# A change to a kernel

A Trainium2 kernel in raw Bass. Each change is traced through the code before it is run; then its result is given, and at the end why.

## The inputs

From the reference program:

~~~python
D_MODEL = 1024
BATCH = 1
SEQ = 256
DEPTH = 1
MEM_LEN = 256
NORM_EPS = 1e-6
SSD_HEAD_DIM = 64
SSD_HEADS = D_MODEL // SSD_HEAD_DIM
SSD_INNER = SSD_HEADS * SSD_HEAD_DIM
SSD_GROUPS = 4
SSD_HEADS_PER_GROUP = SSD_HEADS // SSD_GROUPS
SSD_STATE = 128
SSD_CONV = 4
SSD_CHUNK = 128
SSD_CONV_CH = SSD_INNER + 2 * SSD_GROUPS * SSD_STATE
FOX_HEAD_DIM = 128
FOX_HEADS = D_MODEL // FOX_HEAD_DIM
FOX_INNER = FOX_HEADS * FOX_HEAD_DIM
Q_BLOCK = 128
N_BRANCH = 2
IN_SPLITS = (SSD_INNER, SSD_CONV_CH, SSD_HEADS, FOX_INNER, FOX_INNER, FOX_INNER, FOX_HEADS, N_BRANCH * D_MODEL)
IN_COLS = sum(IN_SPLITS)
X_HEADS = 4
X_HEAD_DIM = D_MODEL // X_HEADS
N_EXPERTS = 32
TOP_K = 4
D_EXPERT = D_MODEL
SWIGLU_ALPHA = 1.702
SWIGLU_LIMIT = 7.0
EXPERT_BLOCK = 128
kernel_name = 'hybrid_ssd_fox_moe_layer'
~~~

The reference program's inputs, by name, type and shape:

~~~text
x: float32 [1, 256, 1024]
mem: float32 [1, 256, 1024]
norm_mix_g: float32 [1, 1024]
w_in: float32 [1, 1024, 8216]
conv_w: float32 [1, 4, 2048]
conv_b: float32 [1, 2048]
dt_bias: float32 [1, 16]
a_log: float32 [1, 16]
d_skip: float32 [1, 16]
ssd_norm_g: float32 [1, 1024]
w_ssd_branch: float32 [1, 1024, 1024]
b_forget: float32 [1, 8]
w_fox_branch: float32 [1, 1024, 1024]
b_gates: float32 [1, 2, 1024]
w_out: float32 [1, 1024, 1024]
norm_cross_g: float32 [1, 1024]
norm_mem_g: float32 [1, 1024]
w_cross_q: float32 [1, 1024, 1024]
w_cross_kv: float32 [1, 1024, 2048]
w_cross_o: float32 [1, 1024, 1024]
norm_ffn_g: float32 [1, 1024]
w_router: float32 [1, 1024, 32]
b_router: float32 [1, 32]
w_expert_in: float32 [1, 32, 1024, 2048]
b_expert_in: float32 [1, 32, 2048]
w_expert_out: float32 [1, 32, 1024, 1024]
b_expert_out: float32 [1, 32, 1024]
norm_final_g: float32 [1024]
~~~

## The kernel

This version passes the check below. Parts that the changes do not touch are left out, as marked.

~~~python
from contextlib import ExitStack
import numpy as np
import concourse.bass as bass
from concourse import mybir
D = 1024
S = 256
P = 128
KT = D // P
TB = S // P
SSD_H, SSD_P = 16, 64
SSD_G = 4
FOX_H = 8
# ... lines 13 to 15 left out
SLOTS = 64
# ... lines 17 to 32 left out
def layer_program(nc, x, mem, norm_mix_g, w_in, conv_w, conv_b, dt_bias, a_log, d_skip, ssd_norm_g,
# ... lines 34 to 41 left out
    def add(name, w, col0, *numbers):
# ... lines 43 to 67 left out
    SPLIT = {"u": 0, "yssd": 4, "mu": 8, "merged": 12, "u2": 16}
# ... lines 69 to 72 left out
    PJ = 3
    with ExitStack() as ctx:
        def sb(name, shape, dt=f32):
            return ctx.enter_context(nc.sbuf_tensor(name, shape, dt))
        def sem(name):
            return ctx.enter_context(nc.semaphore(name))
        PAGE = 2048
        arena = sb("arena", [P, 25 * PAGE])
        arena_at = nc.sbuf_base - 4 * 25 * PAGE
        def page(n, count=PAGE, at=0):
            return arena[:, n * PAGE + at:n * PAGE + at + count]
# ... lines 84 to 87 left out
        xin = tiles(page(0), TB)
# ... lines 89 to 107 left out
        raw_w = [w_raw[:, j, :, :] for j in range(2)]
        w_hi = rounded("w_hi", 12, [P, 4, KT, P])
        w_lo = rounded("w_lo", 10, [P, 4, KT, P])
        splits = {}
        for name, first in (("A", 16), ("B", 18), ("C", 8)):
            splits[name] = [rounded(f"{name}_{part}", first + j, [P, KT, S]) for j, part in enumerate(("hi", "lo"))]
        A_, B_, C_ = splits["A"], splits["B"], splits["C"]
        muT = tiles(page(20), KT)
        sq = tiles(page(21), KT)
        hT = tiles(page(22), KT)
        xtok = tiles(page(22), TB)
        uT = tiles(page(23), KT)
        def w_at(at, n):
            return page(12, n, at)
        xgs, xgT, glu, sig, lin, actT, ys = (w_at(512 * j, 512) for j in range(7))
        sgT, sg = w_at(3584, 256), w_at(3840, 256)
        outsb = tiles(page(1), TB)
# ... lines 125 to 132 left out
        prow = late[:, 1024:1152]
        prow2 = late[0:16, 1152:1280]
        raw, sp, af = (tiles(late[:, at:at + 48], TB) for at in (1280, 1328, 1376))
        dt = tiles(late[:, 1424:1456], TB)
        alog, dall = late[:, 1456:1472], late[:, 1472:1488]
        dsk, bdf = late[:, 1488:1496], late[:, 1496:1520]
        W_AT = (0, 2, 4, 6, 8, 10, 14, 16, 18, 20, 23)
        prow3 = late[0:2, 1536:2048]
        b1raw = tiles(page(1), 2)
        gfin = sb("gfin", [P, D])[:, :]
        b1p = sb("b1p", [P, 2, 512], f32r)
        halves = sb("halves", [P, P])
        selb = sb("selb", [P, P], f32r)
        pe1x = sb("pe1x", [P, NI])
        ident = sb("ident", [P, P])
        tri = sb("tri", [P, 384])
        c_d = sb("c_d", [P, 1])
# ... lines 150 to 155 stand in the diff
        st = sb("st", [P, TB])
        gst = sb("gst", [P, TB, SSD_G])
        mx = sb("mx", [P, 2, 2])
        warm = st[:, 0:1]
        rsum = sb("rsum", [P, 2, 2])
        rinv = sb("rinv", [P, 2, 2])
# ... lines 162 to 170 left out
        def table(n, rows=P):
            at = [next(table_at) for _ in range(n)][0]
# ... lines 173 to 188 left out
        further = slice(NE, NI)
        sel = wrt[:, 0:4, :].rearrange("p k n -> p (k n)")
        i8 = sb("i8", [P, TB, 8], u32)
        smal = sb("smal", [P, TB, 4])
        ec = sb("ec", [NE, 8])
        meta = sb("meta", [1, NI + 1], i32)
# ... lines 195 to 207 stand in the diff
        squared = sem("squared")
        sq_summed = sem("sq_summed")
        ms_psum, ms_root, st_ready, ms_rows, normed, normed_tiles = (sem("ms_psum"), sem("ms_root"), sem("st_ready"),
                                                       sem("ms_rows"), sem("normed"), sem("normed_tiles"))
# ... lines 212 to 228 left out
        x_psum, x_max, x_exp, x_norm = sem("x_psum"), sem("x_max"), sem("x_exp"), sem("x_norm")
        xpt_psum, xpt_copied, xo_psum, ox_hi, ox_lo = (sem("xpt_psum"), sem("xpt_copied"),
# ... lines 231 to 238 stand in the diff
        table_ready, item_psum, item_ready, meta_ready = (
            sem("table_ready"), sem("item_psum"), sem("item_ready"), sem("meta_ready"))
# ... lines 241 to 249 left out
        xg_psum, xg_copied, xgt_psum, xgt_ready = (sem("xg_psum"), sem("xg_copied"),
                                                   sem("xgt_psum"), sem("xgt_ready"))
# ... lines 252 to 258 stand in the diff
            last = CHUNKS * (NE - 2)
            if n < last:
# ... lines 261 to 297 left out
        def _(sp_):
            for half in range(2):
                cols = slice(512 * half, 512 * (half + 1))
                sp_.dma_start(xin[:, :, cols], x[0][:, cols].rearrange("(b p) d -> p b d", p=P)).then_inc(ld_xs[half], 16)
            def load(u):
                if u >= 2:
                    sp_.wait_ge(w_lo_ready, 2 * (u - 1))
                sp_.dma_start(raw_w[u % 2], units[u][2].rearrange("(k p) n -> p k n", p=P)).then_inc(w_loaded[u % 2], 16)
            def piece(m, k):
                n, h, cols = m // 2, m % 2, slice(PAGE * k, PAGE * (k + 1))
# ... lines 308 to 313 stand in the diff
            sp_.dma_start(bdf[:, 0:16], dt_bias[0].partition_broadcast(P)).then_inc(ld_small, 16)
# ... lines 315 to 321 stand in the diff
                if u == unit("fox", 1):
                    sp_.wait_ge(f_psum, FOX_H)
                    for g in range(4):
                        sp_.dma_start(b1raw[32 * g:32 * (g + 1), :, :], b_ein[0].rearrange("e (b j) -> e b j", b=2)).then_inc(ld_b1, 16)
            sp_.wait_ge(a_lo_ready, SPLIT["merged"] + 4)
            sp_.wait_ge(b1_ready, 2)
            ahead = [(0, 0), (0, 1), (1, 0), (1, 1), (2, 0), (2, 1), (10, 0), (10, 1)]
            for u in range(unit("out", 3), unit("cv", 1)):
                load(u)
                if ahead:
                    if ahead[0] == (10, 0):
                        sp_.wait_ge(a_lo_ready, SPLIT["u2"] + 4)
                    piece(*ahead.pop(0))
            load(unit("cv", 1))
            sp_.wait_ge(w_done, 2 * unit("cq", 3) + 2)
# ... lines 337 to 353 left out
            sp_.wait_ge(w_done, 2 * (NU - 1))
            piece(5, 0)
            sp_.wait_ge(w_done, 2 * NU)
# ... lines 357 to 359 left out
            sp_.wait_ge(ms_psum, 2)
            piece(9, 1)
            sp_.dma_start(gfin, norm_final_g.partition_broadcast(P)).then_inc(ld_g, 16)
            owner = {e_slot(m // 2, m % 2): m for m in range(11)}
            for n in range(CHUNKS, CHUNKS * NE):
                for h in range(2):
# ... lines 366 to 378 left out
                    if n >= PIECES:
                        for k in range(2):
                            cols = slice(PAGE * k, PAGE * (k + 1))
                            sp_.dma_start(e_half(n, h)[:, cols], e_source(n, h)[:, cols]).then_inc(last_loaded[n - PIECES][2 * h + k], 16)
# ... lines 383 to 396 left out
                    for s in range(CHUNKS):
                        whole(sp_, e, s, s)
# ... lines 399 to 405 stand in the diff
        def _(pool):
            done = [0]
# ... lines 408 to 411 left out
            nc.gpsimd.memset(ident[:, :], 0.0).then_inc(pool_chain, 1)
# ... lines 413 to 416 left out
            nc.gpsimd.affine_select(out=ident[:, :], in_=ident[:, :], compare_op=ALU.not_equal, fill=1.0,
                                    base=0, pattern=[[-1, P]], channel_multiplier=1).then_inc(consts, 1)
            nc.gpsimd.memset(c_d[:, :], 1.0 / D).then_inc(consts, 1)
            nc.gpsimd.memset(eps[:, :], EPS).then_inc(consts, 1)
            for at in (0, 256):
                nc.gpsimd.affine_select(out=tri[:, at:at + P], in_=tri[:, at:at + P], compare_op=ALU.is_ge,
                                        fill=0.0, base=0, pattern=[[1, P]], channel_multiplier=-1).then_inc(consts, 1)
                nc.gpsimd.affine_select(out=fmask[:, at:at + P], in_=fmask[:, at:at + P], compare_op=ALU.is_ge,
                                        fill=MASKED, base=0, pattern=[[-1, P]], channel_multiplier=1).then_inc(consts, 1)
            nc.gpsimd.memset(c_g[:, :], 1.0 / 256).then_inc(consts, 1)
            nc.gpsimd.memset(c_s[:, :], -float(SLOTS)).then_inc(consts, 1)
            link(nc.gpsimd.iota(iotai[:, :, :], pattern=[[0, 2], [1, NI]], base=0, channel_multiplier=0))
            nc.gpsimd.tensor_copy(iota[:, :, :], iotai[:, :, :]).then_inc(consts, 1)
            link(nc.gpsimd.iota(rowi[:, :], pattern=[[0, 1]], base=0, channel_multiplier=1))
            nc.gpsimd.tensor_copy(rowf[:, :], rowi[:, :]).then_inc(consts, 1)
            nc.gpsimd.memset(xb[:, :, 0:4], 0.0).then_inc(consts, 1)
            pool.wait_ge(consts, 12)
            link(nc.gpsimd.memset(halves[:, :], 0.0))
            for h in range(2):
                rows = slice(64 * h, 64 * (h + 1))
                link(nc.gpsimd.memset(halves[rows, rows], 1.0))
            nc.gpsimd.tensor_scalar(islot[:, :, :], iota[:, :, :], -NO_SLOT, None, ALU.add).then_inc(pool_chain, 1)
            for b in range(2):
                nc.gpsimd.tensor_scalar(ifurther[:, b, :], iota[0:NE, 0, :], float(b - NE), None, ALU.add).then_inc(pool_chain, 1)
            for b in range(MAX_EXTRA):
# ... lines 442 to 453 stand in the diff
                                    ALU.mult).then_inc(wrt_ready, 1)
            pool.wait_ge(cb_ready, SSD_G)
            def group_squares(g):
                pool.wait_ge(gsq, 2 * g + 2)
                nc.gpsimd.tensor_tensor(sq[:, 2 * g, :], sq[:, 2 * g, :], sq[:, 2 * g + 1, :], ALU.add).then_inc(gsq_summed, 1)
            for h in range(SSD_H):
# ... lines 460 to 462 left out
                nc.gpsimd.tensor_tensor(dm[h % 4], dm[h % 4], cbm[:, h // 4, :], ALU.mult).then_inc(s_mt, 1)
            group_squares(3)
            for n in range(2):
# ... lines 466 to 468 left out
                nc.gpsimd.tensor_tensor(sq[:, 0, :], sq[:, 0, :], sq[:, 1, :], ALU.add).then_inc(sq_summed, 1)
            pool.wait_ge(w_done, 2 * NU)
# ... lines 471 to 473 left out
        def _(pe):
            mm = nc.tensor.matmul
            idn = ident[:, :]
            def transposes(src, n):
# ... lines 478 to 483 stand in the diff
                        for tb in range(TB):
                            at = (c % 2) * S + tb * P
                            last = nc.tensor.transpose(ps[:, 4 + j, at:at + P], src[:, tb, c * P:(c + 1) * P], idn)
                    last.then_inc(tr_psum, 1)
            def mean_squares(squares, count, summed=0):
                for c in range(KT):
# ... lines 490 to 493 left out
                    elif c % 2 == 0:
                        pe.wait_ge(squares, count + c // 2 + 1)
# ... lines 496 to 498 left out
                last.then_inc(ms_psum, 1)
            def inverse_rows(n):
                pe.wait_ge(st_ready, n + 1)
                for tb in range(TB):
                    last = mm(ps[:, 3, tb * P:(tb + 1) * P], st[:, tb:tb + 1].to_broadcast([P, P]), idn,
                              start=True, stop=True)
                last.then_inc(ms_rows, 1)
            def project(name, n, act, ready=None, between=None):
                u = unit(name, n)
                a_hi, a_lo = act
                if u >= PJ:
                    on_act, count = drained(u - PJ)
                    pe.wait_ge(act_drained if on_act else dve_drained, count)
                def tile_ready(k):
                    if ready and k % ready[2] == 0:
                        pe.wait_ge(ready[0], ready[1] + k // ready[2] + 1)
                for j in range(2):
                    o = ps[:, u % PJ, j * 256:(j + 1) * 256]
                    if name in BY_TOKEN:
                        pe.wait_ge(w_lo_ready, 2 * u + 2)
                        slots, rows = slice(2 * (u % 2), 2 * (u % 2) + 2), slice(j * P, (j + 1) * P)
                        for k in range(KT):
                            wh, wl = w_hi[:, slots, k, :], w_lo[:, slots, k, :]
                            mm(o, a_hi[:, k, rows], wh, start=(k == 0), stop=False)
                            mm(o, a_hi[:, k, rows], wl, start=False, stop=False)
                            last = mm(o, a_lo[:, k, rows], wh, start=False, stop=(k == KT - 1))
                    else:
                        pe.wait_ge(w_lo_ready, 2 * u + j + 1)
                        s = (2 * u + j) % 4
                        for k in range(KT):
                            if j == 0:
                                tile_ready(k)
                            mm(o, w_hi[:, s, k, :], a_hi[:, k, :], start=(k == 0), stop=False)
                            mm(o, w_hi[:, s, k, :], a_lo[:, k, :], start=False, stop=False)
                            last = mm(o, w_lo[:, s, k, :], a_hi[:, k, :], start=False, stop=(k == KT - 1))
                        if j == 0:
                            last.then_inc(w_done, 1)
                            if between:
                                between()
# ... lines 538 to 552 stand in the diff
                project("xbc", n, A_)
            project("xbc", 4, A_)
            pe.wait_ge(normed, 1)
# ... lines 556 to 562 stand in the diff
                for k in range(KT):
                    last = mm(ps[:, 5, 32 * tb:32 * tb + 24], uT[:, k, tb * P:(tb + 1) * P], wdf[:, k, :],
                              start=(k == 0), stop=(k == KT - 1))
            last.then_inc(df_psum, 1)
            project("z", 0, A_)
            project("z", 1, A_)
            pe.wait_ge(df_raw, 1)
            for j in range(4):
                tb, half = j // 2, j % 2
                pe.wait_ge(xc_ready, 4 * (half + 1))
# ... lines 573 to 577 left out
            pe.wait_ge(consts, 11)
# ... lines 579 to 617 left out
            on_act, count = drained(unit("k", 3))
# ... lines 619 to 632 left out
            for g in range(SSD_G):
                for tb in range(TB):
                    at = (g % 2) * S + tb * P
# ... lines 636 to 674 left out
            for h in range(X_H + 1):
# ... lines 676 to 687 left out
                if h >= 1:
                    pe.wait_ge(x_norm, 2 * h)
                    for m in range(TB):
                        for b in range(TB):
                            at = m * S + b * P
# ... lines 693 to 736 left out
            def keep_clock(bank, n):
                for _ in range(n):
                    mm(ps[:, bank, 0:S], idn, tri[:, 0:S], start=True, stop=True)
            project("co", 3, A_)
            pair(2)
            pe.wait_ge(dve_drained, drained(unit("co", 3))[1])
            logits(3).then_inc(lg_psum, 1)
# ... lines 744 to 750 stand in the diff
            mm(ps[:, 0, NE:2 * NE], tri[:, 0:P], msk[:, 1, :], start=False, stop=True).then_inc(pos_psum, 1)
            mm(ps[0:NE, 3, 0:1], msk[:, 0, :], tri[:, P:P + 1], start=True, stop=False)
            mm(ps[0:NE, 3, 0:1], msk[:, 1, :], tri[:, P:P + 1], start=False, stop=True).then_inc(cnt_psum, 1)
            keep_clock(2, 1)
# ... lines 755 to 777 left out
            def gather(i1):
                pe.wait_ge(sel_ready, 2 * i1)
                for tb in range(TB):
                    for half in range(2):
                        last = mm(ps[64 * half:64 * (half + 1), 2, :], sel[:, 64 * tb:64 * (tb + 1)],
# ... lines 783 to 791 stand in the diff
                    for half in range(2):
                        rows = slice(64 * half, 64 * (half + 1))
                        last = mm(ps[:, 4 + 2 * tb + half, :], sgT[rows, tb * P:(tb + 1) * P], ys[rows, :],
# ... lines 795 to 798 left out
            def bias(b):
                mm(ps[:, b, :], selb[:, :], b1p[:, b, :], start=True, stop=False, skip_group_check=True)
# ... lines 801 to 816 stand in the diff
                        for c in range(2):
                            for b in range(2):
                                for half in range(2):
                                    columns = w[:, 2048 * c + b * DE:2048 * c + (b + 1) * DE].rearrange("p (q a m) -> p q a m", a=2, m=4)
                                    last = mm(ps[64 * half:64 * (half + 1), b, :], xg_cols[:, 2 * h + c, s, :],
# ... lines 822 to 861 left out
            def out_pass(cols, bank, w, h, c):
                for half in range(2):
                    at = D * c + 512 * half
# ... lines 865 to 925 left out
            first = looped // 5
# ... lines 927 to 951 left out
        def _(act):
            A = nc.scalar.activation
# ... lines 954 to 957 left out
                act.wait_ge(act_chain, done[0])
            def squares(n, src):
# ... lines 960 to 966 stand in the diff
                if n < 2:
                    A(st[:, :], smal[:, :, 2], ACT.Sqrt, scale=1.0 / D, bias=eps[:, :]).then_inc(ms_root, 1)
                else:
                    A(st[:, :], ps[:, 3, 508:508 + TB], ACT.Sqrt, bias=eps[:, :]).then_inc(ms_root, 1)
# ... lines 971 to 986 stand in the diff
                    A(xc[:, c, :], xc[:, c, :], ACT.Silu, bias=prm[:, CB + c:CB + c + 1]).then_inc(xc_ready, 1)
            def step(name, n):
                split_weights(unit(name, n) + 1)
                drain(name, n)
            def drain(name, n):
# ... lines 992 to 994 left out
                act.wait_ge(w_done, 2 * u + 2)
                bank = ps[:, u % PJ, :]
# ... lines 997 to 1003 left out
                elif name == "cq":
                    ins = A(qx[:, 2 * n:2 * n + 2, :], two, ACT.Copy, scale=X_SCALE)
                else:
                    for j in range(2):
                        c = 2 * n + j
# ... lines 1009 to 1032 stand in the diff
                if n == 1:
                    act.wait_ge(ld_mem, 16)
                    act.wait_ge(ms_root, 1)
                    squares(1, memin)
# ... lines 1037 to 1042 stand in the diff
                    silu(n - 2)
            split_weights(unit("z", 1))
# ... lines 1045 to 1059 left out
            for n, (first, last, to) in enumerate(((0, 4, head_sums[:, 0:4, :]), (4, SSD_H, head_sums[:, 4:SSD_H, :]),
                                                   (SSD_H, SSD_H + FOX_H, fox_sums))):
                act.dma_start(to, sums[first:last, :].partition_broadcast(P)).then_inc(sums_in[n], 16)
            drain("z", 3)
            for h in range(SSD_H + 3):
# ... lines 1065 to 1069 left out
                if h >= 3 and h % 2 == 1:
                    c = (h - 3) // 2
                    act.wait_ge(gated, c + 1)
                    A(sq[:, c, :], zs[:, c, :], ACT.Square).then_inc(gsq, 1)
            def exps(h):
                act.wait_ge(f_score, 4 * h + 4)
                t = ft[h % 2]
                A(t[:, 0:P], t[:, 0:P], ACT.Exp, bias=mx[:, h % 2, 0:1], accum_out=rsum[:, h % 2, 0:1]).then_inc(f_exp, 1)
                A(t[:, P:384], t[:, P:384], ACT.Exp, bias=mx[:, h % 2, 1:2], accum_out=rsum[:, h % 2, 1:2]).then_inc(f_exp, 1)
# ... lines 1079 to 1122 left out
            def pair_square(name, n):
                act.wait_ge(dve_drained, drained(unit(name, n))[1])
                A(sq[:, 2 * n:2 * n + 2, :], hT[:, 2 * n:2 * n + 2, :], ACT.Square).then_inc(squared, 1)
# ... lines 1126 to 1137 left out
            for h in range(X_H + 1):
                y = h - 1
                if h < X_H:
# ... lines 1141 to 1143 left out
                    for b in range(TB):
                        A(xp[h % 2][:, S * b:S * (b + 1)], ps[:, 6 + h % 2, S * b:S * (b + 1)], ACT.Exp,
                          bias=mx[:, h % 2, b:b + 1], accum_out=rsum[:, h % 2, b:b + 1]).then_inc(x_exp, 1)
                if h >= 1:
# ... lines 1148 to 1150 left out
                    A(xPT, ps[:, 3, :], ACT.Copy).then_inc(xpt_copied, 1)
                if h < X_H:
                    step("cv", h)
                if h >= 1:
                    act.wait_ge(xo_psum, y + 1)
                    A(A_[0][:, 2 * y:2 * y + 2, :].rearrange("p a b -> p (a b)"), ps[:, 4 + y % 2, :], ACT.Copy).then_inc(ox_hi, 1)
# ... lines 1157 to 1162 left out
            def tokens(tb):
                for half in range(2):
                    act.wait_ge(tok_psum, 2 * half + 2)
                    A(xtok[:, tb, 512 * half:512 * (half + 1)], ps[:, 4 + 2 * tb + half, :], ACT.Copy,
                      scale=st[:, tb:tb + 1]).then_inc(tok_ready, 1)
            act.wait_ge(st_ready, 4)
            tokens(0)
            tokens(1)
            act.wait_ge(top_ready, 1)
            for tb in range(TB):
                A(em[:, tb, :], lg[:, tb, :], ACT.Exp, bias=smal[:, tb, 0:1]).then_inc(ex_ready, 1)
# ... lines 1174 to 1180 stand in the diff
                act.wait_ge(glu_ready, i + 1)
                A(sig, glu, ACT.Sigmoid, scale=ALPHA).then_inc(sig_ready, 1)
            def gates(i):
                act.wait_ge(sgt_psum, i + 1)
                A(sgT, ps[:, 3, 0:S], ACT.Copy).then_inc(sgt_ready, 1)
            def acts(i, to=actT):
                act.wait_ge(at_psum, i + 1)
                A(to, ps[:, 0, :], ACT.Copy).then_inc(at_ready, 1)
            def result(i, bank=3):
                act.wait_ge(y_psum, i + 1)
                A(ys, ps[:, bank, :], ACT.Copy).then_inc(y_ready, 1)
# ... lines 1192 to 1200 left out
            A(posT[:, :], ps[0:NE, 3, 0:S], ACT.Copy).then_inc(ptr_ready, 1)
            A(gtT[:, :], ps[0:NE, 3, S:2 * S], ACT.Copy).then_inc(ptr_ready, 1)
# ... lines 1203 to 1206 left out
            A(meta[0:1, 0:NI], ps[0:1, 3, 384:384 + NI], ACT.Copy).then_inc(item_ready, 1)
# ... lines 1208 to 1219 left out
            with act.If(n_items > NE):
                gathered_copy(NE + 1)
                with act.Fori(NE, n_items) as i:
                    item(i)
                A(warm, eps[:, :], ACT.Sqrt)
            for tb in range(TB):
                act.wait_ge(acc_done, tb + 1)
                A(outsb[:, tb, :], ps[:, 4 + 2 * tb:6 + 2 * tb, :].rearrange("p a b -> p (a b)"), ACT.Square,
# ... lines 1228 to 1233 stand in the diff
            done = [0]
            def link(ins):
# ... lines 1236 to 1241 left out
            def split_act(name, src, dst, j):
                dve.wait_ge(a_hi_ready, SPLIT[name] + j + 1)
                pair = slice(2 * j, 2 * j + 2)
                V_.tensor_tensor(dst[1][:, pair, :], src[:, pair, :], dst[0][:, pair, :].bitcast(f32),
                                 ALU.subtract).then_inc(a_lo_ready, 1)
            def apply_norm(n, src, dst, gain, name=None, pair=None):
# ... lines 1248 to 1257 stand in the diff
                if name:
                    dve.wait_ge(normed, n + 1)
# ... lines 1260 to 1270 stand in the diff
                for j in range(2):
                    split_tile(u, j)
            def split_tile(u, j):
                p = 2 * u + j
                dve.wait_ge(w_hi_ready, p + 1)
                V_.tensor_tensor(w_lo[:, p % 4, :, :], raw_w[u % 2][:, :, j * P:(j + 1) * P],
                                 w_hi[:, p % 4, :, :].bitcast(f32), ALU.subtract).then_inc(w_lo_ready, 1)
            def step(name, n):
                split_weights(unit(name, n) + 1)
                drain(name, n)
            def drain(name, n):
# ... lines 1282 to 1284 left out
                dve.wait_ge(w_done, 2 * u + 2)
                bank = ps[:, u % PJ, :]
# ... lines 1287 to 1298 left out
                elif name == "fox":
                    link(V_.tensor_tensor(mtmp[:, pair, :], two, gate[:, 8 + 2 * n:10 + 2 * n, :], ALU.mult))
                    ins = V_.tensor_tensor(merged[:, pair, :], merged[:, pair, :], mtmp[:, pair, :], ALU.add)
                else:
                    ins = V_.tensor_tensor(hT[:, pair, :], hT[:, pair, :], two, ALU.add)
                ins.then_inc(dve_drained, 1)
# ... lines 1305 to 1318 stand in the diff
                    for c in pair:
# ... lines 1320 to 1331 left out
            for n in range(8):
                if n == 4:
# ... lines 1334 to 1339 stand in the diff
            step("z", 0)
            conv(7)
            apply_norm(1, muT, muT, G_MEM)
# ... lines 1343 to 1356 left out
            for j in range(4):
                tb, half = j // 2, j % 2
                dve.wait_ge(xdt_psum, j + 1)
                V_.tensor_tensor(xdt[:, tb, 512 * half:512 * (half + 1)].rearrange("p (h e) -> p h e", e=64),
                                 ps[:, 4 + j, :].rearrange("p (h e) -> p h e", e=64),
                                 dt[:, tb, 8 * half:8 * half + 8].unsqueeze(2).to_broadcast([P, 8, 64]),
                                 ALU.mult).then_inc(xdt_ready, 1)
# ... lines 1364 to 1367 left out
            for g in range(SSD_G):
                dve.wait_ge(cb_psum, g + 1)
                V_.tensor_tensor(cbm[:, g, :], ps[:, 4 + g, 0:384], tri[:, :], ALU.mult).then_inc(cb_ready, 1)
            step("z", 3)
            dve.wait_ge(cum_ready, 2)
            dve.wait_ge(dsk_ready, 2)
# ... lines 1374 to 1494 left out
            for h in range(X_H + 1):
                if h < X_H:
# ... lines 1497 to 1501 left out
                    for b in range(TB):
                        t = xp[h % 2][:, S * b:S * (b + 1)]
                        V_.tensor_scalar(t, t, rinv[:, h % 2, b:b + 1], None, ALU.mult).then_inc(x_norm, 1)
# ... lines 1505 to 1514 left out
            dve.wait_ge(lg_psum, 1)
# ... lines 1516 to 1528 left out
            V_.tensor_scalar(smal[:, :, 0], v8[:, :, 0], -1.0, None, ALU.mult).then_inc(top_ready, 1)
            last.then_inc(msk_ready, 1)
            def selection(i, i1):
                for tb in range(TB):
                    V_.tensor_scalar(sel[:, 64 * tb:64 * (tb + 1)], islot[:, 0, :], ipos[:, tb, bass.ds(i, 1)], None,
                                     ALU.is_equal).then_inc(sel_ready, 1)
# ... lines 1535 to 1541 stand in the diff
                                 ALU.mult).then_inc(xgt_ready, 1)
            dve.wait_ge(pos_psum, 1)
            dve.wait_ge(msk_ready, 1)
            V_.scalar_tensor_tensor(out=posm, in0=msk[:, :, :], scalar=-(NO_SLOT + 1.0),
                                    in1=ps[:, 0, 0:2 * NE].rearrange("p (a b) -> p a b", a=2),
                                    op0=ALU.mult, op1=ALU.add).then_inc(posm_ready, 1)
            dve.wait_ge(posm_ready, 1)
            selection(0, 1)
            bias_row(0)
            dve.wait_ge(cnt_psum, 1)
# ... lines 1552 to 1558 stand in the diff
            V_.tensor_copy(ec[:, 3:4], ps[0:NE, 3, 0:1])
            link(V_.tensor_tensor(ec[:, 2:3], ps[0:NE, 3, 0:1], ec[:, 1:2], ALU.subtract))
            link(V_.tensor_scalar(pe2[:, :], ifurther[:, 0, :], ec[:, 3:4], None, ALU.is_lt))
            link(V_.scalar_tensor_tensor(out=pe2[:, :], in0=ifurther[:, 0, :], scalar=ec[:, 2:3], in1=pe2[:, :],
                                         op0=ALU.is_ge, op1=ALU.mult))
            V_.scalar_tensor_tensor(out=pb2[:, :], in0=ifurther[:, 1, :], scalar=ec[:, 2:3], in1=pe2[:, :],
                                    op0=ALU.subtract, op1=ALU.mult)
            V_.tensor_tensor(pe1[:, :], pe2[:, :], ident[0:NE, 0:NI], ALU.add).then_inc(table_ready, 1)
# ... lines 1567 to 1569 left out
            dve.wait_ge(ex_ready, 2)
# ... lines 1571 to 1581 left out
            def item(i):
                dve.wait_ge(xg_psum, i + 1)
                selection(i + 1, i + 2)
                for tb in range(TB):
                    V_.tensor_scalar(sg[:, P * tb:P * (tb + 1)], islot[:, :, :].rearrange("p a b -> p (a b)"),
                                     ipos[:, tb, bass.ds(i, 1)], igate[:, tb, bass.ds(i, 1)],
                                     ALU.is_equal, ALU.mult).then_inc(sg_ready, 1)
# ... lines 1589 to 1592 left out
                V_.scalar_tensor_tensor(out=lin, in0=lin, scalar=1.0, in1=glu, op0=ALU.add, op1=ALU.mult).then_inc(dve_chain, 1)
                dve.wait_ge(dve_chain, 2 * i + (done[0] + 2))
                dve.wait_ge(sig_ready, i + 1)
                V_.tensor_tensor(lin, lin, sig, ALU.mult).then_inc(act_ready, 1)
# ... lines 1597 to 1601 left out
            with dve.Fori(TABLES_AT + 1, NE - 1) as i:
                item(i)
                gathered_columns(i + 2)
            item(NE - 1)
            with dve.If(n_items > NE):
                gathered_columns(NE + 1)
                with dve.Fori(NE, n_items) as i:
# ... lines 1609 to 1619 stand in the diff
INPUTS = ["x", "mem", "norm_mix_g", "w_in", "conv_w", "conv_b", "dt_bias", "a_log", "d_skip", "ssd_norm_g",
          "w_ssd_branch", "b_forget", "w_fox_branch", "b_gates", "w_out", "norm_cross_g", "norm_mem_g",
          "w_cross_q", "w_cross_kv", "w_cross_o", "norm_ffn_g", "w_router", "b_router", "w_expert_in",
# ... lines 1623 to 1636 left out
~~~

## The check

Each version is built for the chip and then run in the instruction-level simulator with its race detector on. The run must end, and the outputs must be finite and agree with the reference within bounds. A version can fail by a data race, a semaphore race, a deadlock, NaN or inf, wrong values, a read of memory that it has not written, or a refusal by the build. The simulator fills memory that was never written with NaN and refuses most reads of bytes that still belong to an earlier tile. The race detector takes semaphore waits and drains, with what follows from them, as order. Queue order serves between TensorE's matmuls and transposes, except in the row-tile case below; on another engine it does not order a compute instruction's write after an earlier compute instruction's read, whatever the distance. It also counts as data races, when nothing orders them, two engines on one PSUM bank and 32-partition quadrant, reads included; two matmuls from different row tiles of one tiling mode into one bank and quadrant; and two Pool instructions in which different Q7 cores both read or both write the same 16 partitions, the cores being counted from each operand's start partition. A wait on an engine's compute instruction covers its earlier compute instructions. Most reads of SBUF or PSUM bytes last written under another tensor's name are refused, padding included.

## Change 1, to the kernel above

~~~diff
--- before.py
+++ after.py
@@ -150,6 +150,7 @@
         c_s = sb("c_s", [P, P])
         eps = sb("eps", [P, 1])
         prm = sb("prm", [P, 144])
+        gmix = sb("gmix", [P, KT])[:, :]
         brt = sb("brt", [P, NE])
         wrt = sb("wrt", [P, KT, NE])
         actok = sb("actok", [P, TB, 24])
@@ -195,13 +196,13 @@
         ps = ctx.enter_context(nc.psum_tensor("ps", [P, 8, 512], f32))
         CW, CB, G_MIX, G_CROSS, G_MEM, G_FFN, G_SSD, B_GATE = 0, 64, 80, 88, 96, 104, 112, 120
         ld_xs = [sem("ld_x0"), sem("ld_x1")]
-        ld_mem, ld_prm, ld_small = sem("ld_mem"), sem("ld_prm"), sem("ld_small")
+        ld_mem, ld_mix, ld_prm, ld_small = sem("ld_mem"), sem("ld_mix"), sem("ld_prm"), sem("ld_small")
         w_loaded = [sem("w_loaded0"), sem("w_loaded1")]
         w_hi_ready, w_lo_ready = sem("w_hi_ready"), sem("w_lo_ready")
         w_done = sem("w_done")
         a_hi_ready, a_lo_ready = sem("a_hi_ready"), sem("a_lo_ready")
         act_drained, dve_drained = sem("act_drained"), sem("dve_drained")
-        consts, ld_skip, dsk_ready = sem("consts"), sem("ld_skip"), sem("dsk_ready")
+        consts, dsk_ready = sem("consts"), sem("dsk_ready")
         pool_chain, dve_chain, act_chain = sem("pool_chain"), sem("dve_chain"), sem("act_chain")
         prm_psum, prm_ready = sem("prm_psum"), sem("prm_ready")
         tr_psum, tr_copied, tr_squared = sem("tr_psum"), sem("tr_copied"), sem("tr_squared")
@@ -231,8 +232,8 @@
                                                        sem("xo_psum"), sem("ox_hi"), sem("ox_lo"))
         tok_psum, tok_ready = sem("tok_psum"), sem("tok_ready")
         wrt_ready, pos_psum, gt_ready = sem("wrt_ready"), sem("pos_psum"), sem("gt_ready")
-        lg_psum, lg_ready, top_ready, ex_ready, msk_ready = (
-            sem("lg_psum"), sem("lg_ready"), sem("top_ready"), sem("ex_ready"), sem("msk_ready"))
+        lg_psum, x_summed, top_ready, ex_ready, msk_ready = (
+            sem("lg_psum"), sem("x_summed"), sem("top_ready"), sem("ex_ready"), sem("msk_ready"))
         cnt_psum, extra_ready, off_psum, posm_ready, ptr_psum, ptr_ready = (
             sem("cnt_psum"), sem("extra_ready"), sem("off_psum"), sem("posm_ready"),
             sem("ptr_psum"), sem("ptr_ready"))
@@ -252,7 +253,7 @@
         sgt_psum, sgt_ready, at_psum, at_ready = (sem("sgt_psum"), sem("sgt_ready"),
                                                   sem("at_psum"), sem("at_ready"))
         y_psum, y_ready = sem("y_psum"), sem("y_ready")
-        f_inverse = sem("f_inverse")
+        f_inverse, f_ahead = sem("f_inverse"), sem("f_ahead")
         acc_done, f_sq, f_root, out_ready, stored = (sem("acc_done"), sem("f_sq"), sem("f_root"),
                                                      sem("out_ready"), sem("stored"))
         def e_at(n):
@@ -308,6 +309,16 @@
                 sp_.dma_start(e_half(n, h)[:, cols], e_source(n, h)[:, cols]).then_inc(e_loaded[e_slot(n, h)], 16)
             load(0)
             load(1)
+            for at, src in ((CW, conv_w[0].rearrange("k (c p) -> (k c) p", p=P)),
+                            (CB, conv_b[0].rearrange("(c p) -> c p", p=P)),
+                            (G_MIX, norm_mix_g[0].rearrange("(c p) -> c p", p=P)),
+                            (G_CROSS, norm_cross_g[0].rearrange("(c p) -> c p", p=P)),
+                            (G_MEM, norm_mem_g[0].rearrange("(c p) -> c p", p=P)),
+                            (G_FFN, norm_ffn_g[0].rearrange("(c p) -> c p", p=P)),
+                            (G_SSD, ssd_norm_g[0].rearrange("(c p) -> c p", p=P))):
+                sp_.dma_start(prow[at:at + src.shape[0], :], src).then_inc(ld_prm, 16)
+            sp_.dma_start(prow2[:, :], b_gates[0].rearrange("b (c p) -> (b c) p", p=P)).then_inc(ld_prm, 16)
+            sp_.dma_start(prow3[:, :], norm_ffn_g[0].rearrange("(r p) -> r p", p=512)).then_inc(ld_prm, 16)
             sp_.dma_start(memin, mem[0].rearrange("(b p) d -> p b d", p=P)).then_inc(ld_mem, 16)
             sp_.dma_start(wdf[:, :, 0:16], win[:, C_DT:C_DT + 16].rearrange("(k p) n -> p k n", p=P)).then_inc(ld_small, 16)
             sp_.dma_start(wdf[:, :, 16:24], win[:, C_F:C_F + 8].rearrange("(k p) n -> p k n", p=P)).then_inc(ld_small, 16)
@@ -315,7 +326,7 @@
             sp_.dma_start(bdf[:, 16:24], b_forget[0].partition_broadcast(P)).then_inc(ld_small, 16)
             sp_.dma_start(alog[:, :], a_log[0].partition_broadcast(P)).then_inc(ld_small, 16)
             sp_.dma_start(brt[:, :], b_router[0].partition_broadcast(P)).then_inc(ld_small, 16)
-            sp_.dma_start(dall[:, :], d_skip[0].partition_broadcast(P)).then_inc(ld_skip, 16)
+            sp_.dma_start(dall[:, :], d_skip[0].partition_broadcast(P)).then_inc(ld_small, 16)
             sp_.dma_start(wrt[:, :, :], w_router[0].rearrange("(k p) n -> p k n", p=P)).then_inc(ld_small, 16)
             for u in range(2, unit("out", 3)):
                 load(u)
@@ -399,7 +410,7 @@
             for tb in range(TB):
                 for half in range(2):
                     cols = slice(512 * half, 512 * (half + 1))
-                    sp_.wait_ge(out_ready, 2 * tb + half + 1)
+                    sp_.wait_ge(out_ready, 4 if tb else half + 1)
                     sp_.dma_start(out[0, tb * P:(tb + 1) * P, cols], outsb[:, tb, cols]).then_inc(stored, 16)
             sp_.wait_ge(stored, 16 * 2 * TB)
         @block.gpsimd
@@ -442,12 +453,11 @@
                 nc.gpsimd.memset(fulls[:, b:b + 1], float(SLOTS * (b + 1))).then_inc(pool_chain, 1)
             done[0] += 3 + MAX_EXTRA
             pool.wait_ge(pool_chain, done[0])
-            pool.wait_ge(ld_skip, 16)
+            pool.wait_ge(ld_small, 16 * 8)
             for j in range(2):
                 rows = slice(64 * j, 64 * (j + 1))
                 nc.gpsimd.tensor_copy(dsk[rows, :], dall[rows, j:SSD_H:2]).then_inc(dsk_ready, 1)
                 pool.wait_ge(dsk_ready, j + 1)
-            pool.wait_ge(ld_small, 16 * 7)
             pool.wait_ge(prm_ready, 1)
             nc.gpsimd.tensor_tensor(wrt[:, :, :], wrt[:, :, :],
                                     prm[:, G_FFN:G_FFN + KT].unsqueeze(2).to_broadcast([P, KT, NE]),
@@ -478,6 +488,8 @@
                 for j in range(4):
                     if n:
                         pe.wait_ge(tr_copied, 4 * (n - 1) + j + 1)
+                        if j == 3:
+                            pe.wait_ge(prm_ready, 1)
                     elif j % 2 == 0:
                         pe.wait_ge(ld_xs[j // 2], 16)
                     for c in (2 * j, 2 * j + 1):
@@ -538,15 +550,14 @@
                 last.then_inc(w_done, 2 if name in BY_TOKEN else 1)
             pe.wait_ge(consts, 2)
             transposes(xin, 0)
+            inverse_rows(0)
+            project("xbc", 0, A_, (a_lo_ready, SPLIT["u"], 2))
             pe.wait_ge(ld_prm, 16 * 9)
-            nc.tensor.transpose(ps[:, 0, 0:120], prow[0:120, :], ident[0:120, 0:120])
-            nc.tensor.transpose(ps[:, 0, 120:136], prow2[:, :], ident[0:16, 0:16])
+            nc.tensor.transpose(ps[:, 7, 0:120], prow[0:120, :], ident[0:120, 0:120])
+            nc.tensor.transpose(ps[:, 7, 120:136], prow2[:, :], ident[0:16, 0:16])
             for c in range(4):
-                last = nc.tensor.transpose(ps[:, 0, 136 + 2 * c:138 + 2 * c], prow3[:, c:512:4], ident[0:2, 0:2])
+                last = nc.tensor.transpose(ps[:, 7, 136 + 2 * c:138 + 2 * c], prow3[:, c:512:4], ident[0:2, 0:2])
             last.then_inc(prm_psum, 1)
-            inverse_rows(0)
-            pe.wait_ge(prm_ready, 1)
-            project("xbc", 0, A_, (a_lo_ready, SPLIT["u"], 2))
             pe.wait_ge(ld_mem, 16)
             transposes(memin, 1)
             for n in range(1, 4):
@@ -556,7 +567,7 @@
             inverse_rows(1)
             for n in range(5, 8):
                 project("xbc", n, A_)
-            pe.wait_ge(ld_small, 16 * 7)
+            pe.wait_ge(ld_small, 16 * 8)
             pe.wait_ge(normed, 1)
             pe.wait_ge(tr_copied, 8)
             for tb in range(TB):
@@ -744,7 +755,7 @@
             mean_squares(squared, 4, 2)
             for c in range(4, 8):
                 by_token(c)
-            keep_clock(2, 3)
+            keep_clock(2, 1)
             pe.wait_ge(msk_ready, 1)
             mm(ps[:, 0, 0:NE], tri[:, 0:P], msk[:, 0, :], start=True, stop=True)
             mm(ps[:, 0, NE:2 * NE], tri[:, P:2 * P], msk[:, 0, :], start=True, stop=False)
@@ -783,9 +794,11 @@
                                   xtok[:, tb, 512 * half:512 * (half + 1)], start=(tb == 0), stop=(tb == TB - 1))
                 last.then_inc(xg_psum, 1)
             def gathered_transposes(i1):
-                pe.wait_ge(xg_copied, i1)
+                pe.wait_ge(xg_copied, i1 + 1)
                 for m in range(4):
                     last = nc.tensor.transpose(ps[:, 2, m * P:(m + 1) * P], xgs[:, m:512:4], idn)
+                    if m == 1 and type(i1) is int and i1 == 1:
+                        last.then_inc(xgt_psum, 1)
                 last.then_inc(xgt_psum, 1)
             def scatter(each=None):
                 for tb in range(TB):
@@ -801,16 +814,18 @@
             pe.wait_ge(tok_ready, 4)
             gather(1)
             offsets()
-            keep_clock(1, 1)
-            gathered_transposes(1)
             pe.wait_ge(b1_ready, 2)
             pe.wait_ge(selb_ready, 1)
             for b in range(2):
                 bias(b)
+            gathered_transposes(1)
             def weights_in(i, parts):
-                pe.wait_ge(xgt_ready, i + 1)
+                first = type(i) is int and i == 0
+                pe.wait_ge(xgt_ready, i + (1 if first else 2))
                 for s in range(2):
                     for h in range(2):
+                        if first and (s, h) == (0, 1):
+                            pe.wait_ge(xgt_ready, 2)
                         w, loaded = parts[2 * s + h]
                         if loaded:
                             pe.wait_ge(*loaded)
@@ -960,7 +975,7 @@
                 for tb in range(TB):
                     A(page(21, D, D * tb), src[:, tb, :], ACT.Square, accum_out=smal[:, tb, 2:3]).then_inc(tr_squared, 1)
             def root(n):
-                act.wait_ge(*((tr_squared, 2 * n + 2) if n < 2 else (ms_psum, n - 1)))
+                act.wait_ge(*((x_summed, 1), (tr_squared, 6), (ms_psum, 1), (ms_psum, 2))[n])
                 if n:
                     act.wait_ge(st_ready, n)
                     act.wait_ge(ms_rows, n)
@@ -971,16 +986,20 @@
             def split_weights(u):
                 if u == NU:
                     return
+                for j in range(2):
+                    split_tile(u, j)
+            def split_tile(u, j):
+                p = 2 * u + j
                 act.wait_ge(w_loaded[u % 2], 16 * (u // 2 + 1))
-                for j in range(2):
-                    p = 2 * u + j
-                    if p >= 4:
-                        act.wait_ge(w_done, p - 3)
-                    A(w_hi[:, p % 4, :, :], raw_w[u % 2][:, :, j * P:(j + 1) * P], ACT.Copy).then_inc(w_hi_ready, 1)
+                if p >= 4:
+                    act.wait_ge(w_done, p - 3)
+                A(w_hi[:, p % 4, :, :], raw_w[u % 2][:, :, j * P:(j + 1) * P], ACT.Copy).then_inc(w_hi_ready, 1)
             def split_act(name, src, dst, ready, count, step):
                 for j in range(4):
-                    act.wait_ge(ready, count + step * (j + 1))
-                    A(dst[0][:, 2 * j:2 * j + 2, :], src[:, 2 * j:2 * j + 2, :], ACT.Copy).then_inc(a_hi_ready, 1)
+                    split_pair(name, src, dst, ready, count, step, j)
+            def split_pair(name, src, dst, ready, count, step, j):
+                act.wait_ge(ready, count + step * (j + 1))
+                A(dst[0][:, 2 * j:2 * j + 2, :], src[:, 2 * j:2 * j + 2, :], ACT.Copy).then_inc(a_hi_ready, 1)
             def silu(n):
                 for c in (2 * n, 2 * n + 1):
                     act.wait_ge(conved, c + 1)
@@ -1009,24 +1028,21 @@
                         ins = A(gate[:, c, :], bank[:, j * S:(j + 1) * S], ACT.Identity,
                                 bias=prm[:, B_GATE + c:B_GATE + c + 1])
                 ins.then_inc(act_drained, 1)
-            for at, src in ((CW, conv_w[0].rearrange("k (c p) -> (k c) p", p=P)),
-                            (CB, conv_b[0].rearrange("(c p) -> c p", p=P)),
-                            (G_MIX, norm_mix_g[0].rearrange("(c p) -> c p", p=P)),
-                            (G_CROSS, norm_cross_g[0].rearrange("(c p) -> c p", p=P)),
-                            (G_MEM, norm_mem_g[0].rearrange("(c p) -> c p", p=P)),
-                            (G_FFN, norm_ffn_g[0].rearrange("(c p) -> c p", p=P)),
-                            (G_SSD, ssd_norm_g[0].rearrange("(c p) -> c p", p=P))):
-                act.dma_start(prow[at:at + src.shape[0], :], src).then_inc(ld_prm, 16)
-            act.dma_start(prow2[:, :], b_gates[0].rearrange("b (c p) -> (b c) p", p=P)).then_inc(ld_prm, 16)
-            act.dma_start(prow3[:, :], norm_ffn_g[0].rearrange("(r p) -> r p", p=512)).then_inc(ld_prm, 16)
+            act.dma_start(gmix, norm_mix_g[0].rearrange("(c p) -> p c", p=P)).then_inc(ld_mix, 16)
             act.wait_ge(consts, 3)
             A(warm, eps[:, :], ACT.Sqrt)
             for half in range(2):
                 act.wait_ge(ld_xs[half], 16)
-            squares(0, xin)
+                cols = slice(512 * half, 512 * (half + 1))
+                for tb in range(TB):
+                    A(page(21, 512, D * tb + 512 * half), xin[:, tb, cols], ACT.Square,
+                      accum_out=smal[:, tb, 2 + half:3 + half]).then_inc(tr_squared, 1)
             root(0)
-            split_weights(0)
-            split_act("u", uT, A_, normed_tiles, 0, 1)
+            split_tile(0, 0)
+            split_pair("u", uT, A_, normed_tiles, 0, 1, 0)
+            split_tile(0, 1)
+            for j in range(1, 4):
+                split_pair("u", uT, A_, normed_tiles, 0, 1, j)
             act.wait_ge(consts, 12)
             for n in range(8):
                 step("xbc", n)
@@ -1037,6 +1053,8 @@
                 if n == 3:
                     root(1)
                 act.wait_ge(act_drained, n + 1)
+                if n == 0:
+                    act.wait_ge(prm_ready, 1)
                 for c in (2 * n, 2 * n + 1):
                     A(xc[:, c, :], xb[:, c, 1:1 + S], ACT.Copy, scale=prm[:, CW + c:CW + c + 1]).then_inc(conv_begun, 1)
                 if n >= 2:
@@ -1174,7 +1192,8 @@
             def gathered_copy(i1):
                 act.wait_ge(xg_psum, i1)
                 A(xgs, ps[:, 2, :], ACT.Copy).then_inc(xg_copied, 1)
-            gathered_copy(1)
+            act.wait_ge(xg_psum, 1)
+            A(xgs[:, 0:S], ps[:, 2, 0:S], ACT.Copy).then_inc(xg_copied, 1)
             act.wait_ge(meta_ready, 1)
             n_items = act.value_load(meta[0:1, NI:NI + 1], min_val=NE, max_val=MAX_ITEMS)
             def sigmoid(i):
@@ -1228,6 +1247,9 @@
                   accum_out=smal[:, tb, 2:3]).then_inc(f_sq, 1)
                 act.wait_ge(f_sq, tb + 1)
                 A(smal[:, tb, 3:4], smal[:, tb, 2:3], ACT.Sqrt, scale=1.0 / D, bias=eps[:, :]).then_inc(f_root, 1)
+            act.wait_ge(f_inverse, 2)
+            act.wait_ge(f_ahead, 1)
+            A(outsb[:, 1, 0:512], xgs, ACT.Copy, scale=smal[:, 1, 1:2]).then_inc(out_ready, 1)
         @block.vector
         def _(dve):
             V_ = nc.vector
@@ -1248,10 +1270,13 @@
                 dve.wait_ge(ms_rows, n + 1)
                 for c in range(KT):
                     ins = V_.scalar_tensor_tensor(out=dst[:, c, :], in0=src[:, c, :],
-                                                  scalar=prm[:, gain + c:gain + c + 1], in1=ps[:, 3, 0:S],
+                                                  scalar=gmix[:, c:c + 1] if gain is None else prm[:, gain + c:gain + c + 1],
+                                                  in1=ps[:, 3, 0:S],
                                                   op0=ALU.mult, op1=ALU.mult)
                     if name and c % 2 == 1 and c < KT - 1:
                         ins.then_inc(normed_tiles, 1)
+                        if c == 1 and n == 0:
+                            split_tile(0, 0)
                         if c >= 3:
                             split_act(name, dst, pair, c // 2 - 1)
                 ins.then_inc(normed, 1)
@@ -1260,11 +1285,14 @@
                     V_.engine_nop().then_inc(normed_tiles, 1)
                     split_act(name, dst, pair, 2)
                     split_act(name, dst, pair, 3)
-                    split_tile(0, 1)
+                    if n == 0:
+                        split_tile(0, 1)
             def copies(n, dst):
                 for j in range(4):
-                    dve.wait_ge(tr_psum, 4 * n + j + 1)
-                    V_.tensor_copy(dst[:, 2 * j:2 * j + 2, :].rearrange("p a b -> p (a b)"), ps[:, 4 + j, :]).then_inc(tr_copied, 1)
+                    copy_pair(n, dst, j)
+            def copy_pair(n, dst, j):
+                dve.wait_ge(tr_psum, 4 * n + j + 1)
+                V_.tensor_copy(dst[:, 2 * j:2 * j + 2, :].rearrange("p a b -> p (a b)"), ps[:, 4 + j, :]).then_inc(tr_copied, 1)
             def split_weights(u):
                 if u == NU:
                     return
@@ -1305,14 +1333,15 @@
                 if name == "fox":
                     dve.wait_ge(dve_drained, drained(u)[1])
                     V_.engine_nop().then_inc(merge_made, 1)
-            copies(0, hT)
+            for j in range(3):
+                copy_pair(0, hT, j)
+            dve.wait_ge(tr_squared, 4)
+            V_.tensor_tensor(smal[:, :, 2], smal[:, :, 2], smal[:, :, 3], ALU.add).then_inc(x_summed, 1)
             inverse(0)
-            dve.wait_ge(prm_psum, 1)
-            V_.tensor_copy(prm[:, :], ps[:, 0, 0:144]).then_inc(prm_ready, 1)
-            dve.wait_ge(prm_ready, 1)
+            copy_pair(0, hT, 3)
+            dve.wait_ge(ld_mix, 16)
             dve.wait_ge(tr_copied, 4)
-            split_tile(0, 0)
-            apply_norm(0, hT, uT, G_MIX, "u", A_)
+            apply_norm(0, hT, uT, None, "u", A_)
             def conv(n):
                 pair = (2 * n, 2 * n + 1)
                 for tap in range(1, 4):
@@ -1334,6 +1363,8 @@
                     inverse(1)
                 step("xbc", n)
                 if n == 0:
+                    dve.wait_ge(prm_psum, 1)
+                    V_.tensor_copy(prm[:, :], ps[:, 7, 0:144]).then_inc(prm_ready, 1)
                     copies(1, muT)
                 else:
                     conv(n - 1)
@@ -1535,7 +1566,7 @@
             def bias_row(i):
                 V_.tensor_scalar(selb[:, :], halves[:, :], pe1x[:, bass.ds(i, 1)], None, ALU.mult).then_inc(selb_ready, 1)
             def gathered_columns(i1):
-                dve.wait_ge(xgt_psum, i1)
+                dve.wait_ge(xgt_psum, i1 + 1)
                 V_.tensor_tensor(xgT.rearrange("p (m a j) -> p m a j", m=4, a=2),
                                  ps[:, 2, :].rearrange("p (m a j) -> p m a j", m=4, a=2),
                                  prm[:, 136:144].rearrange("p (m a) -> p m a", m=4).unsqueeze(3).to_broadcast([P, 4, 2, SLOTS]),
@@ -1552,7 +1583,14 @@
             link(V_.tensor_copy(ec[:, 0:1], ps[0:NE, 3, 0:1]))
             V_.scalar_tensor_tensor(out=ec[:, 4:4 + MAX_EXTRA], in0=fulls[:, :], scalar=ec[:, 0:1], in1=tri[0:NE, P:P + MAX_EXTRA],
                                     op0=ALU.is_lt, op1=ALU.mult, accum_out=ec[:, 1:2]).then_inc(extra_ready, 1)
-            gathered_columns(1)
+            dve.wait_ge(xg_psum, 1)
+            V_.tensor_copy(xgs[:, S:2 * S], ps[:, 2, S:2 * S]).then_inc(xg_copied, 1)
+            for q in range(2):
+                dve.wait_ge(xgt_psum, q + 1)
+                V_.tensor_tensor(xgT[:, q * S:(q + 1) * S].rearrange("p (m a j) -> p m a j", m=2, a=2),
+                                 ps[:, 2, q * S:(q + 1) * S].rearrange("p (m a j) -> p m a j", m=2, a=2),
+                                 prm[:, 136 + 4 * q:140 + 4 * q].rearrange("p (m a) -> p m a", m=2).unsqueeze(3).to_broadcast([P, 2, 2, SLOTS]),
+                                 ALU.mult).then_inc(xgt_ready, 1)
             dve.wait_ge(extra_ready, 1)
             dve.wait_ge(off_psum, 1)
             V_.tensor_scalar(meta[0:1, NI:NI + 1], ps[0:1, 3, 1:2], float(NE), None, ALU.add).then_inc(meta_ready, 1)
@@ -1609,11 +1647,13 @@
                     item(i)
                     gathered_columns(i + 2)
             dve.wait_ge(ld_g, 16)
+            dve.wait_ge(acc_done, 2)
+            V_.tensor_tensor(xgs, ps[:, 6, :], gfin[:, 0:512], ALU.mult).then_inc(f_ahead, 1)
             for tb in range(TB):
                 dve.wait_ge(f_root, tb + 1)
                 V_.reciprocal(smal[:, tb, 1:2], smal[:, tb, 3:4]).then_inc(f_inverse, 1)
                 dve.wait_ge(f_inverse, tb + 1)
-                for half in range(2):
+                for half in range(tb, 2):
                     cols = slice(512 * half, 512 * (half + 1))
                     V_.scalar_tensor_tensor(out=outsb[:, tb, cols], in0=ps[:, 4 + 2 * tb + half, :], scalar=smal[:, tb, 1:2],
                                             in1=gfin[:, cols], op0=ALU.mult, op1=ALU.mult).then_inc(out_ready, 1)
~~~

### Trace

1. Hunks in order.
 - `gmix`: new [P, 8] tensor, 32 bytes per partition.
 - Semaphores: `ld_mix`, `f_ahead` and `x_summed` arrive; `ld_skip` and `lg_ready` go.
 - SP queue: takes the nine `ld_prm` loads; `dall` now counts in `ld_small`; the `out_ready` waits change to 1, 2, 4, 4.
 - Pool: waits `ld_small` 16*8.
 - PE prologue: the parameter transposes move from bank 0 to bank 7, after `project("xbc", 0)`. `transposes` waits `prm_ready` at j == 3.
 - PE experts: `keep_clock` is shortened or removed; `gathered_transposes(1)` moves after `bias` and signals at m == 1; `xg_copied` and `xgt_psum` counts rise by one; `weights_in` splits its first wait.
 - ACT: x squares are done in halves; `split_tile` and `split_pair` appear; the first `xgs` copy covers bank 2 columns 0:256; a final ACT store to `outsb` appears.
 - DVE: `copy_pair`, `x_summed`, the `gmix` norm, a later `prm` copy, a second `xgs` half copy, two half column products, and an early product from bank 6.

2. Who writes `gmix`, and is the read covered? ACT issues `act.dma_start(gmix, ...).then_inc(ld_mix, 16)`, and DVE runs `dve.wait_ge(ld_mix, 16)` before `apply_norm(0, ..., None, ...)`. Element (p, c) is norm_mix_g[c*128+p], the same value that the transpose gave. Its stepped source costs small descriptors, but remains an ordinary HWDGE copy. This access closes.

3. Load counts. `ld_prm`: seven rows in the loop, plus `prow2` and `prow3`, make 9, against 16*9. `ld_small`: two `wdf`, two `bdf`, `alog`, `brt`, `dall`, `wrt` make 8, against 16*8. Both wait for the full total, so no partial completion can satisfy them.

4. The x statistics. ACT makes 2 halves x 2 blocks = 4 increments of `tr_squared`, into `smal` columns 2 and 3. DVE waits for 4, adds, and signals `x_summed`; `root(0)` waits for it. `squares(1)` adds 2, giving the 6 in `root(1)`, and runs after `ms_root` 1, so column 2 has been read. The count agrees.

5. Does the prologue deadlock? ACT: `root(0)`, `split_tile(0, 0)`, then pair 0 waits `normed_tiles` 1. DVE increments that at c == 1 before its own `split_tile(0, 0)`, which waits `w_hi_ready` 1, already issued by ACT. At c == 3 DVE waits `a_hi_ready` 1, which ACT gives after `normed_tiles` 1. ACT then splits tile 1 and pairs 1 to 3; DVE's c == 3 and c == 5 steps and the `engine_nop` after the loop supply the later counts. No cycle appears.

6. Bank 7 for parameters. Its old contents are the fourth transpose pair. `copy_pair(0, hT, 3)` reads it and DVE waits `tr_copied` 4 before the norm; PE has waited for `a_lo_ready` values made after that. So PE's new writes follow the read. DVE then copies bank 7 after `prm_psum`, and PE's memin transposes reach bank 7 at j == 3 only after `prm_ready` 1. ACT's tap-zero multiply also waits for `prm_ready`. PE's path to `prm_psum` waits for neither, so this ends cleanly.

7. First gather. `gather(1)` fills bank 2 on both 64-partition halves and increments `xg_psum`. ACT then executes `act.wait_ge(xg_psum, 1)` and `A(xgs[:, 0:S], ps[:, 2, 0:S], ACT.Copy)`. DVE executes `dve.wait_ge(xg_psum, 1)` and `V_.tensor_copy(xgs[:, S:2 * S], ps[:, 2, S:2 * S])`. Columns 0:256 and 256:512 differ, but both lie in the one 2 KiB bank, across all four quadrants. Does anything order the two reads? ACT's copy has only `xg_psum` in front. DVE's predecessors wait `cnt_psum` and its own chain, not `xg_copied`. PE waits `xg_copied` 2 only in `gathered_transposes(1)`, after both. Nothing orders them. The Trainium skill's PSUM page says that any two engines on one bank and quadrant collide, read against read and disjoint columns included. This is a bank race.

8. The transpose split. PE signals `xgt_psum` at m == 1, then writes m = 2 and 3 into `ps[:, 2, 256:512]`. DVE at q == 0 waits `xgt_psum` 1 and reads `ps[:, 2, 0:256]`. PE has no wait between m == 1 and m == 2, so a TensorE write and a VectorE read share bank 2 in every quadrant. A second race follows from the same split.

9. Count of these semaphores. `xg_copied` reaches 2 only with both half copies, since ACT's next copy needs a gather issued after the transposes. `xgt_psum` reaches 2 after m == 3. `xgt_ready` gives 1 and 2, and `weights_in(0, ...)` waits 1, then 2 at (s, h) = (0, 1), where the column blocks 2h+c turn to 2 and 3. Values and counts are sound; only the bank sharing is not.

10. The tail. DVE waits `acc_done` 2 and reads `ps[:, 6, :]` into `xgs`. ACT at tb = 1 waits `acc_done` 2 and squares `ps[:, 6:8, :]`. ACT waits for `f_ahead` only after both squares, and DVE waits for `f_root` only after its product. Bank 6 is therefore read by two engines without order: a third race.

11. Does the ACT increment of `out_ready` satisfy the wrong wait? It follows `f_inverse` 2, whose reciprocal comes after both tb = 0 stores on DVE, so 1 and 2 belong to DVE. The tb = 1 waits need all 4. ACT's `xgs` read follows `f_ahead`, and the value is acc * g * inverse, in another order but equal within rounding.

12. Weighing. The prologue rewrite closes by its waits. The expert start does not: bank 2 is read by ACT and DVE from the same `xg_psum` count, then read by DVE while PE still writes it, and bank 6 repeats the pattern at the tail. Left-out lines cannot insert a wait between the printed neighbours. The forecast is a data race on PSUM bank 2, met first at the split `xgs` copy.

Verdict before the run: it fails with a data race (chance of passing: 3 in 100).

### Result

The version was refused by the build.

~~~text
ValueError: Your last dimension for in_norm_mix_g ap.ap=[[1, 128], [128, 8]] isn't contiguous! This results in O(n) DMAs for 1 element each. Fix or silence with `dma_start(..., allow_slow_non_contiguous=True)` or `with nc.allow_non_contiguous_dma(reason=...)`, which add [1, 1] padding
  line 1674, in kernel: layer_program(nc, *args)
  line 966, in layer_program: @block.scalar
  line 1031, in _: act.dma_start(gmix, norm_mix_g[0].rearrange("(c p) -> p c", p=P)).then_inc(ld_mix, 16)
~~~

## Trying a fix

The build refuses the ACT load of `gmix` at line 1031. In `in_norm_mix_g ap.ap=[[1, 128], [128, 8]]` each pair is a step and a count: 128 partitions at step 1, then 8 elements at step 128. The last dimension is therefore not contiguous, and the 1024 values become 1024 runs of one element. The change's `"(c p) -> p c"` caused this. Step 2 saw the stepped source but took it as legal. A repair can read rows of 128 contiguous values and turn them on chip, still without waiting for the nine `ld_prm` loads. Rows 0:8 of `gfin` can hold them, since its own load waits for `ms_psum` 2. PE transposes them into bank 0 before `project("xbc", 0)`, and DVE copies them to `gmix`. Most of the parameter loads moved to SP use `"(c p) -> c p"`, and all have contiguous last dimensions.

~~~diff
--- before.py
+++ after.py
@@ -198,4 +198,5 @@
         ld_xs = [sem("ld_x0"), sem("ld_x1")]
         ld_mem, ld_mix, ld_prm, ld_small = sem("ld_mem"), sem("ld_mix"), sem("ld_prm"), sem("ld_small")
+        mix_psum, mix_ready = sem("mix_psum"), sem("mix_ready")
         w_loaded = [sem("w_loaded0"), sem("w_loaded1")]
         w_hi_ready, w_lo_ready = sem("w_hi_ready"), sem("w_lo_ready")
@@ -551,4 +552,6 @@
             pe.wait_ge(consts, 2)
             transposes(xin, 0)
+            pe.wait_ge(ld_mix, 16)
+            nc.tensor.transpose(ps[:, 0, 0:KT], gfin[0:KT, 0:P], ident[0:KT, 0:KT]).then_inc(mix_psum, 1)
             inverse_rows(0)
             project("xbc", 0, A_, (a_lo_ready, SPLIT["u"], 2))
@@ -1029,5 +1032,5 @@
                                 bias=prm[:, B_GATE + c:B_GATE + c + 1])
                 ins.then_inc(act_drained, 1)
-            act.dma_start(gmix, norm_mix_g[0].rearrange("(c p) -> p c", p=P)).then_inc(ld_mix, 16)
+            act.dma_start(gfin[0:KT, 0:P], norm_mix_g[0].rearrange("(c p) -> c p", p=P)).then_inc(ld_mix, 16)
             act.wait_ge(consts, 3)
             A(warm, eps[:, :], ACT.Sqrt)
@@ -1340,5 +1343,7 @@
             inverse(0)
             copy_pair(0, hT, 3)
-            dve.wait_ge(ld_mix, 16)
+            dve.wait_ge(mix_psum, 1)
+            V_.tensor_copy(gmix, ps[:, 0, 0:KT]).then_inc(mix_ready, 1)
+            dve.wait_ge(mix_ready, 1)
             dve.wait_ge(tr_copied, 4)
             apply_norm(0, hT, uT, None, "u", A_)
~~~

The row load is contiguous, and `ld_mix`, `mix_psum` and `mix_ready` order its use. PE's first projection waits for an `a_lo_ready` made after DVE has read bank 0. Two semaphores are added, and a left-out use of `gfin` is a small risk. The build should now get past this load. The unordered accesses to banks 2 and 6 from trace steps 7, 8 and 10 remain, however, so a data race is the likely next result. Chance of passing: 7 in 100.

The patched version failed with a data race.

~~~text
PsumBankConflict: PSUM bank conflict (core 0): Activation READ(ps) and the earlier DVE READ(ps) both use PSUM bank 2, partitions 0-31, and nothing orders them: the earlier instruction is DVE instruction #463 and engine Activation is only synchronized with DVE instructions through #459. Two engines may not access one 2048-byte PSUM bank within the same 32-partition quadrant at the same time, reads included and whether or not their bytes overlap (here partitions 0-127 on DVE and 0-127 on Activation): the bank is one single-ported RAM per partition and the hardware does not arbitrate. On trn2 the NEFF runs to completion and NRT reports TRAINIUM_NC_ERROR_TYPE_PSUM_COLLISION (NRT_EXEC_COMPLETED_WITH_ERR, code 1004), a colliding read can return corrupted data and a colliding Activation or DVE write is mostly dropped; measured for every pairing of a PE write, an Activation read or write and a DVE read or write in one block, clean across quadrants and across banks. Order the two with a semaphore wait, or put them on different banks. (neuron-cc's scheduler fences such pairs, in a pass concour
~~~

### A second try, on top of the first

The run shows that the first fault is gone: the row load builds, and a data race that it hid now shows. The message's Activation READ is the `xgs[:, 0:S]` copy, its earlier DVE READ the `xgs[:, S:2 * S]` copy. Both follow `xg_psum` 1. DVE's read is #463, while Activation knows DVE only through #459. Disjoint columns still share bank 2, as step 7 found. DVE can wait for ACT's `xg_copied` 1, which keeps the split. Step 8 is the same slip: PE signals at m == 1 and writes bank 2 on, so both `xgt_psum` counts can come with the last transpose. Step 10 is another: `f_ahead` must precede ACT's square of bank 6. Waiting there, rather than before DVE's product, leaves that product ahead of both `f_root` counts.

~~~diff
--- before.py
+++ after.py
@@ -801,7 +801,5 @@
                 for m in range(4):
                     last = nc.tensor.transpose(ps[:, 2, m * P:(m + 1) * P], xgs[:, m:512:4], idn)
-                    if m == 1 and type(i1) is int and i1 == 1:
-                        last.then_inc(xgt_psum, 1)
-                last.then_inc(xgt_psum, 1)
+                last.then_inc(xgt_psum, 2 if type(i1) is int and i1 == 1 else 1)
             def scatter(each=None):
                 for tb in range(TB):
@@ -1247,4 +1245,6 @@
             for tb in range(TB):
                 act.wait_ge(acc_done, tb + 1)
+                if tb == 1:
+                    act.wait_ge(f_ahead, 1)
                 A(outsb[:, tb, :], ps[:, 4 + 2 * tb:6 + 2 * tb, :].rearrange("p a b -> p (a b)"), ACT.Square,
                   accum_out=smal[:, tb, 2:3]).then_inc(f_sq, 1)
@@ -1252,5 +1252,4 @@
                 A(smal[:, tb, 3:4], smal[:, tb, 2:3], ACT.Sqrt, scale=1.0 / D, bias=eps[:, :]).then_inc(f_root, 1)
             act.wait_ge(f_inverse, 2)
-            act.wait_ge(f_ahead, 1)
             A(outsb[:, 1, 0:512], xgs, ACT.Copy, scale=smal[:, 1, 1:2]).then_inc(out_ready, 1)
         @block.vector
@@ -1590,4 +1589,5 @@
                                     op0=ALU.is_lt, op1=ALU.mult, accum_out=ec[:, 1:2]).then_inc(extra_ready, 1)
             dve.wait_ge(xg_psum, 1)
+            dve.wait_ge(xg_copied, 1)
             V_.tensor_copy(xgs[:, S:2 * S], ps[:, 2, S:2 * S]).then_inc(xg_copied, 1)
             for q in range(2):
~~~

Bank 2 now passes from ACT to DVE to PE and back to DVE, and bank 6 from DVE to ACT. The counts stay 2 for `xg_copied`, `xgt_psum` and `xgt_ready`. ACT's first copy needs only `xg_psum` from this sequence, and DVE's early product needs only `ld_g` and `acc_done`, so the new waits close no printed cycle. A fault in a left-out expert line remains possible, but the three known races are closed, which makes a pass likely. Chance of passing: 80 in 100.

The patched version passed the check.

The run confirms the row load and the ordered banks in the simulator, not on a chip; no hunk was tested alone. The patch cures the faults but gives up the overlap of the two `xgs` copies, of the first column product with the last transposes, and of DVE's early product with ACT's second square. "ahead of both `f_root` counts" is false: ACT can give `f_root` 1 without `f_ahead`. The use of `gfin` guessed that no left-out line needs those rows.

## Why change 1 failed

The rule comes from the message: in raw Bass the builder refuses a DMA whose last dimension is not contiguous unless told to allow it. Before the change, the gain was loaded as rows of 128 adjacent elements, and a TensorE transpose put it on partitions. The second rule is the check's: two engines may share a bank and quadrant only in an order. One ACT copy of all of `xgs` gave that order before.

On a chip. The build refuses this version, so no program exists and nothing reaches a chip.

The trace in hindsight. Step 2 went wrong. It tested the wait on `ld_mix` and the index c*128+p, noted that the "stepped source costs small descriptors", and closed with "remains an ordinary HWDGE copy". It assumed without checking that the builder takes such a source. The diff showed the difference: the removed load ends in `c p`, with p adjacent, while the new one ends in `p c`, with a step of 128 and no flag.

The build stopped before any race check. Once the load was mended, the run reported the race of step 7. The races of steps 8 and 10 were never reported; they follow from the check's rule on two engines in one bank and quadrant, and the patched version orders both. Step 12 named the race that the first try's run reported, but left out that a build refusal precedes every race.

To carry over. When a change replaces a row load plus an on-chip transpose by a DMA that turns the vector itself, write out the source's [step, count] pairs. In raw Bass, if the last step is above 1 and neither the call nor a block around it gives permission, expect the builder to refuse it before any race can be seen.
